# A change to a kernel

A Trainium2 kernel in Tile. Each change is traced through the code before it is run; then its result is given, and at the end why.

## The inputs

From the reference program:

~~~python
D_MODEL = 2048
BATCH = 1
SEQ = 256
DEPTH = 1
SSM_WIDTH = D_MODEL // 2
SSM_GROUP = 16
SSM_GROUPS = SSM_WIDTH // SSM_GROUP
SSM_STATE = 64
ATTN_WIDTH = D_MODEL - SSM_WIDTH
HEAD_DIM = 128
N_HEADS = ATTN_WIDTH // HEAD_DIM
DILATED_BRANCHES = ((128, 1), (512, 4), (2048, 16))
FFN_HIDDEN = ((8 * D_MODEL + 3 * 256 - 1) // (3 * 256)) * 256
IN_PROJ_WIDTH = SSM_WIDTH + 3 * ATTN_WIDTH
N_MOD = 6
DT_MIN = 1e-3
DT_MAX = 1e-1
NORM_EPS = 1e-6
MASK_VALUE = -1e30
GRID_W = 64
MEM_LEN = 256
EPS = 1e-6
NA_HEADS = 8
NA_HEAD_DIM = 128
NA_WIDTH = NA_HEADS * NA_HEAD_DIM
NA_ROWS_MAX = 8
NA_COLS = 16
MLA_HEADS = 8
MLA_Q_RANK = 512
MLA_KV_RANK = 256
MLA_NOPE_DIM = 128
MLA_ROPE_DIM = 64
MLA_V_DIM = 128
MLA_QK_DIM = MLA_NOPE_DIM + MLA_ROPE_DIM
MLA_WIDTH = MLA_HEADS * MLA_V_DIM
ROPE_THETA = 10000.0
Q_BLOCK = 128
D_MIX = NA_WIDTH + MLA_WIDTH
IN_WIDTH = 3 * NA_WIDTH + MLA_Q_RANK + MLA_KV_RANK + MLA_ROPE_DIM
X_HEADS = 4
X_HEAD_DIM = D_MODEL // X_HEADS
def setup_inputs(seed=0):
    out = dict(first_inputs(seed))
    for name, value in second_inputs(seed + 1).items():
        if name != "x":
            out[name + "_2"] = value
    return out
def setup_inputs(seed=0):
    import zlib
    import numpy as np
    out = dict(_drawn_inputs(seed))
    spreads = {}
    factors = {'norm1_w': 8.0,
     'ssm_a_re': 64.0,
     'ssm_a_im': 43.096,
     'ssm_log_dt': 60.272,
     'ssm_b_re': 60.352,
     'ssm_b_im': 64.0,
     'ssm_c_re': 60.232,
     'ssm_c_im': 64.0,
     'q_norm_w': 8.0,
     'k_norm_w': 8.0,
     'norm2_w': 7.186,
     'q_norm_2': 7.149,
     'kv_norm_2': 4.162,
     'na_out_norm_2': 5.143,
     'mla_out_norm_2': 5.336,
     'ln_mem_2': 8.0,
     'mem_norm_2': 8.0,
     'ln_ffn_2': 5.092,
     'final_norm_2': 8.068}
    for name, (base, spread) in spreads.items():
        noise = np.random.default_rng([zlib.crc32(name.encode()), seed]).standard_normal(out[name].shape)
        drawn = base * np.exp(spread * noise) if base else spread * noise
        out[name] = __import__('jax').numpy.asarray(drawn.astype(out[name].dtype))
    for name, factor in factors.items():
        out[name] = (out[name] * factor).astype(out[name].dtype)
    return out
~~~

## The kernel

This version passes the check below. Parts that the changes do not touch are left out, as marked.

~~~python
import math
from contextlib import ExitStack
import numpy as np
import concourse.bass as bass
import concourse.tile as tile
from concourse import mybir
from concourse.masks import make_identity
F32 = mybir.dt.float32
F32R = mybir.dt.float32r
AF = mybir.ActivationFunctionType
OP = mybir.AluOpType
AX = mybir.AxisListType
PSUM = bass.MemoryType.PSUM
DRAM = bass.MemoryType.DRAM
D = 2048
EPS = 1e-6
FG = 11
SECTIONS = ((0, 4), (4, 8), (8, 11))
NPAIR = 32
SP = 4
NSEC = NPAIR // SP
def _token_order():
    t = np.arange(256).reshape(2, 32, 4).transpose(0, 2, 1).reshape(256)
    return t
def _wtiles(w, cols=512):
    k, n = w.shape
    g = n // cols
    return np.ascontiguousarray(
        w.reshape(k // 512, 4, 128, g, cols).transpose(3, 0, 2, 1, 4))
def _pp(v):
    return np.ascontiguousarray(v.reshape(-1, 128).T)
def _vec_layout():
    names = (("c", 16), ("norm1_w", 16), ("norm2_w", 16), ("mem_norm_2", 16),
             ("ln_mix_2", 16), ("ln_mem_2", 16), ("ln_ffn_2", 16), ("q_norm_w", 1),
             ("k_norm_w", 1), ("q_norm_2", 4), ("kv_norm_2", 2), ("na_out_norm_2", 8),
             ("mla_out_norm_2", 8))
    out, o = {}, 0
    for n, k in names:
        out[n] = (o, k)
        o += k
    return out, o
VEC, NVEC = _vec_layout()
# ... lines 43 to 63 left out
def layout(inp):
# ... lines 65 to 77 left out
    a["w_out"] = _wtiles(g["w_out"][0])
# ... lines 79 to 102 left out
    def state(v):
        return v.reshape(32, 2, 64).transpose(1, 2, 0).reshape(128, 32)
    ldt = np.repeat(g["ssm_log_dt"][0].reshape(64, 1), 64, axis=1)
    dd = np.tile(g["ssm_d"][0].reshape(32, 32).T, (4, 1))
# ... lines 107 to 119 left out
def unlayout(o):
    t = o.reshape(4, 128, 2, 512).transpose(2, 1, 0, 3).reshape(256, 2048)
    out = np.empty((1, 256, 2048), t.dtype)
    out[0, _token_order()] = t
    return out
class Core:
    NU = 49
    NU2 = 11
    NR, NW = 4, 4
    def __init__(self, ctx, tc):
        self.tc, self.nc = tc, tc.nc
        nc = self.nc
        def pool(name, **k):
            return ctx.enter_context(tc.tile_pool(name=name, bufs=1, **k))
# ... lines 134 to 136 left out
        self.n = 0
        self.ident = self.const([128, 128], "ident")
        make_identity(nc, self.ident)
        self.ones = self.const([128, 128], "ones")
        nc.gpsimd.memset(self.ones, 1.0)
        self.mhalf = self.const([128, 8], "mhalf")
        nc.gpsimd.memset(self.mhalf, -0.5)
    def nm(self, p="t"):
        self.n += 1
        return f"{p}{self.n}"
    def const(self, shape, name):
        return self.cp.tile(list(shape), F32, name=name)
    def unit(self, shape=(128, 512), dtype=F32):
        return self.up.tile(list(shape), dtype, name=self.nm("u"), tag="u", bufs=self.NU)
    def small(self, n=8):
        m = 8 if n <= 8 else 32
        t = self.sp.tile([128, m], F32, name=self.nm("s"), tag=f"s{m}", bufs=24 if m == 8 else 12)
        return t[:, :n]
    def pg(self):
        return self.pp.tile([128, 2, 512], F32, name=self.nm("g"), tag="g", bufs=2)
    def pm(self, shape=(128, 512)):
        return self.pp.tile(list(shape), F32, name=self.nm("m"), tag="m", bufs=4)
    def raw(self, src):
        shape = list(src.shape)
        r = self.wp.tile(shape, F32, name=self.nm("r"), tag="r", bufs=self.NR)
        self.nc.sync.dma_start(r, src)
        return r
    def split_tile(self, r, shared):
        nc = self.nc
        cols = r.shape[-1]
        out = []
        for i in range(2):
            h = self.wp.tile([128, 2, cols], F32R, name=self.nm("h"), tag="h", bufs=self.NW)
            l = self.wp.tile([128, 2, cols], F32R, name=self.nm("l"), tag="l", bufs=self.NW)
            nc.scalar.activation(h, r[:, 2 * i:2 * i + 2], AF.Copy)
            e = nc.gpsimd if i < shared else nc.vector
            e.tensor_tensor(l, r[:, 2 * i:2 * i + 2], h.bitcast(F32), op=OP.subtract)
            out.append((h, l))
        return out
    def mm3(self, ps, acts, parts, first, last):
        nc = self.nc
        h, l = parts
        n = h.shape[-1]
        for k, (ah, al) in enumerate(acts):
            for t in range(2):
                s = slice(t * 128, (t + 1) * 128)
                nc.tensor.matmul(ps[:, t, :n], al[:, s], h[:, k], start=first and k == 0, stop=False)
                nc.tensor.matmul(ps[:, t, :n], ah[:, s], h[:, k], start=False, stop=False)
        for k, (ah, al) in enumerate(acts):
            for t in range(2):
                s = slice(t * 128, (t + 1) * 128)
                nc.tensor.matmul(ps[:, t, :n], ah[:, s], l[:, k], start=False,
                                 stop=last and k == len(acts) - 1)
    def tr4(self, src, k):
        ps = self.pm((128, 2, 256))
        for j in range(2):
            for t in range(2):
                self.nc.tensor.transpose(ps[:, j, t * 128:(t + 1) * 128],
                                         src[t][:, (k + j) * 128:(k + j + 1) * 128], self.ident)
        return ps
    def acts2(self):
        return self.unit((128, 2, 256), F32R), self.unit((128, 2, 256), F32R)
    def chunks(self, src, n=4, w=None, ab=None):
        nc = self.nc
        out = []
        for k in range(0, n, 2):
            ps = self.tr4(src, k)
            h, l = self.acts2()
            if w is None and ab is None:
                self.split(ps, h, l)
            for j in range(2):
                if w is not None:
                    self.split(ps[:, j], h[:, j], l[:, j], w(k + j))
                elif ab is not None:
                    a, b = ab(k + j)
                    f = self.up.tile([128, 256], F32, name=self.nm("f"), tag="f", bufs=3)
                    nc.scalar.activation(h[:, j], ps[:, j], AF.Identity, scale=a, bias=b)
                    nc.vector.tensor_scalar(f, ps[:, j], a, b, op0=OP.mult, op1=OP.add)
                    nc.vector.tensor_tensor(l[:, j], f, h[:, j].bitcast(F32), op=OP.subtract)
                out.append((h[:, j], l[:, j]))
        return out
    def split(self, ps, h, l, w=None):
        nc = self.nc
        if w is None:
            nc.scalar.activation(h, ps, AF.Copy)
            nc.vector.tensor_tensor(l, ps, h.bitcast(F32), op=OP.subtract)
        else:
            nc.scalar.activation(h, ps, AF.Copy, scale=w)
            nc.vector.scalar_tensor_tensor(l, ps, w, h.bitcast(F32), op0=OP.mult, op1=OP.subtract)
    def plain(self, src, w=1.0):
        out = []
        for k in (0, 2):
            ps = self.tr4(src, k)
            o = self.unit((128, 2, 256))
            self.nc.scalar.activation(o, ps, AF.Copy, scale=w)
            out.append(o)
        return out
    def sumsq(self, src, acc):
        n = src.shape[-1]
        j = self.up.tile([128, 512], mybir.dt.bfloat16, name=self.nm("j"), tag="junk", bufs=1)
        self.nc.scalar.activation(j[:, :n], src, AF.Square, accum_out=acc)
    def rstd(self, ss, n, width, out=None):
        nc = self.nc
        r = self.small(n) if out is None else out
        m = self.small(n)
        nc.vector.tensor_scalar(m, ss, 1.0 / width, EPS, op0=OP.mult, op1=OP.add)
        nc.gpsimd.tensor_tensor(r, m, self.mhalf[:, :n], op=OP.pow)
        return r
    def row_rstd(self, ss, out=None):
        t = self.small(2)
        self.nc.vector.tensor_reduce(t, ss, axis=AX.X, op=OP.add)
        return self.rstd(t, 2, float(D), out)
    def softmax(self, src, scale):
        nc = self.nc
        nm, sm, r = self.small(2), self.small(2), self.small(2)
        nc.vector.tensor_reduce(nm, src, axis=AX.X, op=OP.max, negate=True)
        if scale != 1.0:
            nc.vector.tensor_scalar(nm, nm, scale, None, op0=OP.mult)
        p = self.unit((128, 2, 256))
        for t in range(2):
            nc.scalar.activation(p[:, t], src[:, t], AF.Exp, bias=nm[:, t:t + 1], scale=scale,
                                 accum_out=sm[:, t:t + 1])
        nc.vector.reciprocal(r, sm)
        nc.gpsimd.tensor_tensor(p, p, r.unsqueeze(2).to_broadcast([128, 2, 256]), op=OP.mult)
        return p
    def flip(self, p):
        nc = self.nc
        ps = self.pm((128, 2, 256))
        for t in range(2):
            for s in range(2):
                nc.tensor.transpose(ps[:, s, t * 128:(t + 1) * 128], p[:, t, s * 128:(s + 1) * 128],
                                    self.ident)
        pt = self.unit((128, 2, 256))
        nc.scalar.activation(pt, ps, AF.Copy)
        return pt
    def values(self, ps, v, c, pt):
        for s in range(2):
            self.nc.tensor.matmul(ps, v[s][:, c * 128:(c + 1) * 128], pt[:, s], start=s == 0, stop=s == 1)
class Flow:
    def __init__(self, k):
        self.k = k
        self.order, self.fed, self.loaded = [], 0, []
        self.tasks = []
        self.ready = []
        self.main = None
        self.share, self.nth = (0,), 0
    def add(self, task, rate=1):
        self.tasks.append([task, rate, 0.0])
        return self.tasks[-1]
    def step(self):
        for e in list(self.tasks):
            e[2] += e[1]
            while e[2] >= 1:
                e[2] -= 1
                try:
                    next(e[0])
                except StopIteration:
                    self.tasks.remove(e)
                    break
    def until(self, cond):
        n = 0
        while not cond():
            self.step()
            n += 1
            assert n < 500, "nothing left that could bring it about"
    def feed(self, ahead):
        while self.fed < len(self.order) and len(self.loaded) < ahead:
            self.loaded.append(self.k.raw(self.order[self.fed][1]))
            self.fed += 1
    def run(self, main, other, tick):
        k = self.k
        next(main)
        for g in other.values():
            next(g)
        prev = None
        for kind, _ in self.order:
            self.feed(k.NR)
            r = self.loaded.pop(0)
            if kind != "w":
                other[kind].send(r)
                continue
            parts = k.split_tile(r, self.share[self.nth % len(self.share)])
            self.nth += 1
            if prev is not None:
                main.send(prev)
                self.step()
                tick()
            prev = parts
        try:
            main.send(prev)
        except StopIteration:
            pass
        self.until(lambda: not self.tasks)
def drain(s):
    for _ in s:
        pass
def pipeline(gens):
    live, gens = [], list(gens)
# ... lines 335 to 345 left out
class Ssm:
    def __init__(self, k, a, pool):
        self.k, self.a, self.pool = k, a, pool
        nc = k.nc
        self.p = pool.tile([128, 4, 32], F32, name="ssm_p")
        nc.sync.dma_start(self.p, a["ssm_p"])
        self.i32 = pool.tile([128, 32], F32, name="i32")
        nc.gpsimd.tensor_copy(self.i32, k.ident[:, 0:32])
        for q in range(1, 4):
            nc.gpsimd.tensor_tensor(self.i32, self.i32, k.ident[:, 32 * q:32 * q + 32], op=OP.add)
        self.sec = {}
        self.done = self.complete = -1
        self.late = None
    def params(self):
        k, nc = self.k, self.k.nc
        V = nc.vector
        NA = 7
        keep = lambda n: k.cp.tile([128, 32], F32, name=n)
        tmp = lambda: k.small(32)
        wide = lambda: k.up.tile([128, NA * 32], F32, name=k.nm("q"), tag="u", bufs=k.NU)
        def tt(a, b, op, out=None):
            o = (tmp if a.shape[-1] == 32 else wide)() if out is None else out
            V.tensor_tensor(o, a, b, op=op)
            return o
        def ts(a, s1, op0, s2=None, op1=None, out=None):
            o = (tmp if a.shape[-1] == 32 else wide)() if out is None else out
            if s2 is None:
                V.tensor_scalar(o, a, float(s1), None, op0=op0)
            else:
                V.tensor_scalar(o, a, float(s1), float(s2), op0=op0, op1=op1)
            return o
        def stt(a, s1, b, op0, op1):
            o = (tmp if a.shape[-1] == 32 else wide)()
            V.scalar_tensor_tensor(o, a, float(s1), b, op0=op0, op1=op1)
            return o
        are, aim, ldt = self.p[:, 0], self.p[:, 1], self.p[:, 2]
        base = k.cp.tile([128, 32], F32, name="base_e")
# ... lines 383 to 385 left out
        def exp(x):
            p = tmp()
            nc.gpsimd.tensor_tensor(p, base, x, op=OP.pow)
            c = ts(x, -100.0, OP.max, corr, OP.mult)
            c = tt(c, p, OP.mult)
            return tt(p, c, OP.add)
# ... lines 392 to 412 left out
        r2 = tt(r, r, OP.mult)
        yield
        def poly(cs):
            o = ts(r2, cs[0], OP.mult, cs[1], OP.add)
            for c in cs[2:]:
                o = tt(o, r2, OP.mult)
                o = ts(o, c, OP.add)
            return o
        f = math.factorial
        s = poly([1.0 / f(9), -1.0 / f(7), 1.0 / f(5), -1.0 / f(3)])
        s = tt(s, r2, OP.mult)
        s = tt(s, r, OP.mult)
        s = tt(s, r, OP.add)
        yield
        c = poly([-1.0 / f(10), 1.0 / f(8), -1.0 / f(6), 1.0 / f(4), -0.5])
        c = tt(c, r2, OP.mult)
        c = ts(c, 1.0, OP.add)
        yield
        ab = stt(kq, -1.0, kq, OP.mult, OP.max)
        ck = ts(ab, -1.0, OP.mult, 1.0, OP.add)
        sk = ts(ab, -1.0, OP.mult, 2.0, OP.add)
        sk = tt(sk, kq, OP.mult)
        sn = k.cp.tile([128, NA * 32], F32, name="sn")
        cs = k.cp.tile([128, NA * 32], F32, name="cs")
# ... lines 437 to 459 left out
    def prep(self, s):
        k, nc, pool = self.k, self.k.nc, self.pool
        G, A = nc.gpsimd, nc.scalar
# ... lines 463 to 465 left out
        def small():
            return pool.tile([128, 2, SP, 32], F32, name=k.nm("v"), tag="v32", bufs=3)
        def bb(x, n):
            return x[:, pr].unsqueeze(1).unsqueeze(3).to_broadcast([128, 2, SP, n])
        def cmul(o, a, b, n, conj=False):
            u, v = small()[:, :, :, :n], small()[:, :, :, :n]
            G.tensor_tensor(u, a, bb(b[0], n), op=OP.mult)
            G.tensor_tensor(v, a, bb(b[1], n), op=OP.mult)
            G.tensor_tensor(o[:, 0], u[:, 0], v[:, 1], op=OP.add if conj else OP.subtract)
            G.tensor_tensor(o[:, 1], u[:, 1], v[:, 0], op=OP.subtract if conj else OP.add)
        yield
        X = pool.tile([128, 2, SP, 4, 32], F32, name=k.nm("X"), tag="X", bufs=1)
        cmul(X[:, :, :, 3], bc[:, 0:2], self.z, 32)
        yield
        for j in (2, 1, 0):
            cmul(X[:, :, :, j], X[:, :, :, j + 1], self.abar, 32)
            if j == 2:
                self.finish()
            yield
        while self.done < s - 1:
            yield
        C = pool.tile([128, 2, SP, 5, 32], F32, name=k.nm("C"), tag="C", bufs=2)
        A.activation(C[:, 0, :, 0], bc[:, 2], AF.Copy)
        A.activation(C[:, 1, :, 0], bc[:, 3], AF.Copy, scale=-1.0)
        for j in range(4):
            cmul(C[:, :, :, j + 1], C[:, :, :, j], self.abar, 32, True)
            yield
        xt = [k.unit((128, SP, 128)) for _ in range(2)]
        for i in range(2):
            ps = k.pm((128, SP, 128))
            for j in range(SP):
                nc.tensor.transpose(ps[:, j], X[:, i, j].rearrange("p a b -> p (a b)"), k.ident)
            A.activation(xt[i], ps, AF.Copy)
        yield
        E = k.unit((128, 2, SP, 64))
# ... lines 501 to 514 left out
        T = k.unit((128, SP, 128))
# ... lines 516 to 520 left out
        self.late = (s, xt, C, T, E, m4, rep, dI)
    def finish(self):
        if self.late is None:
            return
        k, nc = self.k, self.k.nc
        s, xt, C, T, E, m4, rep, dI = self.late
        self.late = None
        ps = k.pm((128, SP, 4, 32))
        for j in range(SP):
            for i in range(2):
                nc.tensor.matmul(ps[:, j].rearrange("p a b -> p (a b)"),
                                 rep[i][:, j].rearrange("p a b -> p (a b)"),
                                 C[:, i, j, 0:4].rearrange("p a b -> p (a b)"), start=i == 0, stop=False)
            nc.tensor.matmul(ps[:, j, 0], k.ident, dI[:, j], start=False, stop=True)
        for q in range(4):
            r = slice(32 * q, 32 * q + 32)
            nc.scalar.activation(T[r, :, 32 * q:128].rearrange("p a (t c) -> p a t c", c=32),
                         ps[r, :, 0:4 - q], AF.Copy)
        self.sec[s] = (xt, C, T, E, m4)
    def run(self, s, u4, ytok):
        k, nc = self.k, self.k.nc
        V, G = nc.vector, nc.gpsimd
        xt, C, T, E, m4 = self.sec.pop(s)
        unit = lambda: k.unit((128, 2, SP, 64))
        S = k.pm((128, 2, SP, 64))
        for i in range(2):
            for q in range(SP):
                nc.tensor.matmul(S[:, i, q], xt[i][:, q], u4[:, q], start=True, stop=True)
        eb = [E[:, i].unsqueeze(1).to_broadcast([128, 2, SP, 64]) for i in range(2)]
        fl = lambda t: t.rearrange("p i a b -> p (i a b)")
        a, b, c = unit(), unit(), unit()
        V.tensor_tensor(a, S, eb[0], op=OP.mult)
        V.tensor_tensor(b, S, eb[1], op=OP.mult)
        V.tensor_tensor(a[:, 0], a[:, 0], b[:, 1], op=OP.add)
        V.tensor_tensor(a[:, 1], a[:, 1], b[:, 0], op=OP.subtract)
        V.tensor_tensor_scan(fl(b), fl(m4), fl(a), initial=0.0, op0=OP.mult, op1=OP.add)
        yield
        V.tensor_tensor(a, b, eb[0], op=OP.mult)
        V.tensor_tensor(c, b, eb[1], op=OP.mult)
        V.tensor_tensor(a[:, 0], a[:, 0], c[:, 1], op=OP.subtract)
        V.tensor_tensor(a[:, 1], a[:, 1], c[:, 0], op=OP.add)
        yield
        ps = k.pm((128, SP, 64))
        for q in range(SP):
            nc.tensor.matmul(ps[:, q], T[:, q], u4[:, q], start=True, stop=False)
            for i in range(2):
                nc.tensor.matmul(ps[:, q, 1:64], C[:, i, q, 1:5].rearrange("p a b -> p (a b)"),
                                 a[:, i, q, 0:63], start=False, stop=i == 1)
        self.done = s
        y4 = self.pool.tile([128, SP, 64], F32, name=k.nm("y"), tag="y4", bufs=2)
        nc.scalar.activation(y4, ps, AF.Gelu_apprx_tanh)
        yield
        for h in range(2):
            V.transpose(ytok[h].rearrange("p (a b) -> p a b", b=32), y4[:, :, 32 * h:32 * h + 32])
        self.complete = s
        yield
def build(ctx, tc, A, out):
    nc = tc.nc
    V, S, G, PE, SY = nc.vector, nc.scalar, nc.gpsimd, nc.tensor, nc.sync
    ctx.enter_context(tc.manual_schedule())
    k = Core(ctx, tc)
    fl = Flow(k)
    unit, keep = k.unit, lambda n, m=2: k.const([128, m], n)
    pool2 = []
    def unit2(shape=(128, 512)):
        return pool2[0].tile(list(shape), F32, name=k.nm("w"), tag="u2", bufs=k.NU2)
    vec = k.const([128, NVEC], "vec")
    S.dma_start(vec, A["vec"])
    mem = [[unit() for _ in range(2)] for _ in range(4)]
    def load_mem(gs):
        for g in gs:
            for t in range(2):
                SY.dma_start(mem[g][t], A["mem"][g][:, t])
    def v(n, i, m=1):
        return vec[:, VEC[n][0] + i:VEC[n][0] + i + m]
    W = fl.order
    def tiles(name, g, kbs):
        return [("w", A[name][g, kb]) for kb in kbs]
    def ada_tiles(*halves):
        return [("a", A["w_ada"][h, kb]) for h in halves for kb in range(8)]
    def mixed(ws, as_, lag=0):
        n, m = len(ws) - lag, len(as_)
        j = 0
        for i, w in enumerate(ws):
            W.append(w)
            while j < m and j * n < (i + 1) * m:
                W.append(as_[j])
                j += 1
        W.extend(as_[j:])
    R4 = range(4)
    mixed(sum([tiles("w_xk", g, R4) for g in R4] + [tiles("w_xv", g, R4) for g in R4], []),
          ada_tiles(2, 0, 3, 1), 3)
    PROJ = (("u", 0), ("q", 2), ("k", 4), ("v", 6), ("u", 1), ("q", 3), ("k", 5), ("v", 7))
    ADA = ada_tiles(4, 5, 8, 9, 6, 7)
    mixed(sum([tiles("w_in", g, R4) for _, g in PROJ], [])
          + sum([tiles("w_out", g, (2, 3)) for g in R4], [])
          + sum([tiles("w_glu", g, (0, 1)) for g in (0, 1)], [])
          + sum([tiles("w_out", g, (0, 1)) for g in R4], []), ADA, 3)
    def ffn_tiles(wg, wu, wd):
        ws = []
        for a, b in SECTIONS:
            for f in range(a, b):
                ws += tiles(wg, f, R4) + tiles(wu, f, R4)
            for g in R4:
                ws += tiles(wd, g, range(a, b))
        return ws
    f1 = ffn_tiles("wg1", "wu1", "wd1")
    mixed(f1[:32], ada_tiles(10, 11))
    W.extend(f1[32:])
    QKV = [(n, g) for g in (0, 1) for n in range(3)]
    for n, g in QKV[:3]:
        W.extend(tiles("w_qkv2", 2 * n + g, R4))
    W.extend(tiles("w_cq", 0, R4) + tiles("w_ckv", 0, R4))
    for n, g in QKV[3:]:
        W.extend(tiles("w_qkv2", 2 * n + g, R4))
    W.extend(tiles("w_ukv", 0, (0,)) + tiles("w_ukv", 1, (0,)))
    for g in (0, 2, 1):
        W.extend(tiles("w_uq", g, (0,)))
    for i in range(2):
        for g in R4:
            W.extend(tiles("w_out2", g, (2 * i, 2 * i + 1)))
    for g in R4:
        W.extend(tiles("w_xq", g, R4))
    XO = [(0, (0, 1, 2)), (1, (0, 1, 2)), (0, (3,)), (1, (3,)), (2, R4), (3, R4)]
    for g, kbs in XO:
        W.extend(tiles("w_xo", g, kbs))
    W.extend(ffn_tiles("wg2", "wu2", "wd2"))
    open_ps = {}
    def group(acts, done, kbs, key=None, first=True, last=True):
        ps = open_ps.pop(key) if not first else k.pg()
        for i, kb in enumerate(kbs):
            parts = yield
            fl.until(lambda: kb in acts)
            for j in range(2):
                k.mm3(ps, acts[kb][2 * j:2 * j + 2], parts[j], first and i == 0 and j == 0,
                      last and i == len(kbs) - 1 and j == 1)
        if last:
            fl.add(done(ps))
        else:
            open_ps[key] = ps
    def tok(ps, r=None, n=512):
        o = [unit() for _ in range(2)]
        for t in range(2):
            S.activation(o[t][:, :n], ps[:, t, :n], AF.Copy, scale=1.0 if r is None else r[:, t:t + 1])
        return o
    def row_stats(src, ss, g):
        for t in range(2):
            k.sumsq(src[t], ss[:, t, g:g + 1])
    new_ss = lambda name: k.const([128, 2, 4], name)
    x = [[None, None] for _ in R4]
    def load_x(g):
        for t in range(2):
            x[g][t] = unit()
            S.dma_start(x[g][t], A["x"][g][:, t])
    cond = k.const([128, 16], "cond")
    S.activation(cond, v("c", 0, 16), AF.Silu)
    cnt = k.const([128, 384], "cnt")
    rope = k.const([128, 2, 2, 32], "rope")
    wqk = k.const([128, 1], "wqk")
    V.tensor_tensor(wqk, v("q_norm_w", 0), v("k_norm_w", 0), op=OP.mult)
    V.tensor_scalar(wqk, wqk, 128.0 ** -0.5, None, op0=OP.mult)
    mk = [k.dp.tile([128, 4, 256], F32, name=f"mk{g}") for g in R4]
    mv = [k.dp.tile([128, 2, 512], F32, name=f"mv{g}") for g in R4]
    r_mem, r1 = keep("r_mem"), keep("r1")
    m_acts = {}
    ss_mem, ss1 = new_ss("ss_mem"), new_ss("ss1")
    def s_mem():
        for gs in ((0, 1), (2, 3)):
            load_mem(gs)
            for g in gs:
                m_acts[g] = k.chunks(mem[g], w=lambda j: v("mem_norm_2", 4 * g + j))
            fl.feed(1)
        yield
        for g in R4:
            row_stats(mem[g], ss_mem, g)
            if g % 2:
                yield
        mem.clear()
        k.row_rstd(ss_mem, r_mem)
    def keys(g):
        def done(ps):
            o = tok(ps, r_mem)
            yield
            kt = k.plain(o)
            yield
            for i in range(2):
                SY.dma_start(mk[g][:, 2 * i:2 * i + 2], kt[i])
        return done
    def vals(g):
        def done(ps):
            o = tok(ps, r_mem)
            yield
            for t in range(2):
                SY.dma_start(mv[g][:, t], o[t])
        return done
    md = {i: k.const([128, 16], f"mod{i}") for i in (0, 1, 3, 4)}
    gate = {2: [], 5: []}
    def s_ada():
        for h in (2, 0, 3, 1, 4, 5, 8, 9, 6, 7, 10, 11):
            acc = k.up.tile([128, 1024], F32, name=k.nm("acc"), tag="acc", bufs=2)
            G.memset(acc, 0.0)
            S.dma_start(acc[0:1], A["b_ada"][:, h * 1024:h * 1024 + 1024])
            for kb in range(8):
                r = yield
                for j in range(2):
                    V.scalar_tensor_tensor(acc, r[:, j], cond[:, 2 * kb + j:2 * kb + j + 1], acc,
                                           op0=OP.mult, op1=OP.add)
            fl.add(ada_end(h // 2, h % 2, acc))
        yield
    def ada_end(i, half, acc):
        if i in gate:
            yield
            for j in range(2):
                ps = k.pm()
                PE.matmul(ps, k.ones, acc[:, 512 * j:512 * j + 512], start=True, stop=True)
                row = (unit if i == 2 else unit2)()
                S.activation(row, ps, AF.Copy)
                gate[i].append(row)
            return
        yield
        ps = k.pm((128, 8))
        for j in range(8):
            PE.matmul(ps[:, j:j + 1], acc[:, j * 128:(j + 1) * 128], k.ones[:, 0:1], start=True, stop=True)
        o = md[i][:, 8 * half:8 * half + 8]
        if i in (1, 4):
            w = v("norm1_w" if i == 1 else "norm2_w", 8 * half, 8)
            V.scalar_tensor_tensor(o, ps, 1.0, w, op0=OP.add, op1=OP.mult)
        else:
            V.tensor_copy(o, ps)
        got.add((i, half))
        yield
    got = set()
    def scaled(g, r):
        xs = [unit() for _ in range(2)]
        for t in range(2):
            S.activation(xs[t], x[g][t], AF.Copy, scale=r[:, t:t + 1])
        return xs
    def modulate(xs, g, i):
        return k.chunks(xs, ab=lambda j: (md[i + 1][:, 4 * g + j:4 * g + j + 1],
                                          md[i][:, 4 * g + j:4 * g + j + 1]))
    acts1 = {}
    def s_norm1():
        for _ in range(8):
            yield
        for g in R4:
            load_x(g)
        S.dma_start(cnt, A["cnt1"])
        S.dma_start(rope, A["rope"].rearrange("p (a b c) -> p a b c", a=2, b=2))
        for _ in range(4):
            yield
        for g in R4:
            row_stats(x[g], ss1, g)
            yield
        k.row_rstd(ss1, r1)
        yield
        for g in R4:
            xs = scaled(g, r1)
            x[g] = [None, None]
            while (0, g // 2) not in got or (1, g // 2) not in got:
                yield
            acts1[g] = modulate(xs, g, 0)
            yield
    U4 = {}
    qT, kT, vt, rq = {}, {}, {}, {}
    def heads_rstd(o, out=None):
        ss = k.small(8)
        for t in range(2):
            for h in R4:
                k.sumsq(o[t][:, h * 128:(h + 1) * 128], ss[:, 4 * t + h:4 * t + h + 1])
        return k.rstd(ss, 8, 128.0, out)
    def done_u(g):
        def done(ps):
            o = tok(ps)
            for s in R4:
                u4 = unit((128, SP, 64))
                for t in range(2):
                    V.transpose(u4[:, :, 32 * t:32 * t + 32],
                                o[t][:, 128 * s:128 * s + 128].rearrange("p (a b) -> p a b", b=32))
                U4[4 * g + s] = u4
            yield
        return done
    def done_q(g):
        def done(ps):
            o = tok(ps)
            yield
            q = k.plain(o, wqk)
            rq[g] = heads_rstd(o, keep(f"rq{g}", 8))
            qT[2 * g], qT[2 * g + 1] = q
            yield
        return done
    def done_k(g):
        def done(ps):
            o = tok(ps)
            r = heads_rstd(o)
            yield
            for t in range(2):
                for h in R4:
                    ov = o[t][:, 128 * h:128 * h + 128]
                    S.activation(ov, ov, AF.Copy, scale=r[:, 4 * t + h:4 * t + h + 1])
            yield
            kT[2 * g], kT[2 * g + 1] = k.plain(o)
            yield
        return done
    def done_v(g):
        def done(ps):
            vt[g] = tok(ps)
            yield
        return done
    mix = {0: [], 1: [], 2: [], 3: []}
    mixed_acts = {}
    pair = {}
    def head1(h):
# ... lines 833 to 837 left out
        ps = k.pm((128, 384))
        PE.matmul(ps[:, 0:128], q[:, 0:128], kk[:, 0:128], start=True, stop=True)
        PE.matmul(ps[:, 128:384], q[:, 128:256], kk, start=True, stop=True)
        nm, sm, r = k.small(2), k.small(2), k.small(2)
        p = unit((128, 384))
        for t, c in enumerate(cols):
            V.scalar_tensor_tensor(p[:, c], ps[:, c], rq[h // 4][:, 4 * t + h % 4:4 * t + h % 4 + 1],
                                   b[:, c], op0=OP.mult, op1=OP.add)
            V.tensor_reduce(nm[:, t:t + 1], p[:, c], axis=AX.X, op=OP.max, negate=True)
            S.activation(p[:, c], p[:, c], AF.Exp, bias=nm[:, t:t + 1])
        yield
# ... lines 849 to 855 left out
        ps = k.pm((128, 384))
        for i in range(3):
            PE.transpose(ps[:, i * 128:(i + 1) * 128], p[:, i * 128:(i + 1) * 128], k.ident)
        pt = unit((128, 384))
        S.activation(pt, ps, AF.Copy)
        yield
        o = k.pm((128, 256))
        vv = [vt[h // 4][s][:, (h % 4) * 128:(h % 4 + 1) * 128] for s in range(2)]
        PE.matmul(o[:, 0:128], vv[0], pt[:, 0:128], start=True, stop=True)
        PE.matmul(o[:, 128:256], vv[0], pt[:, 128:256], start=True, stop=False)
        PE.matmul(o[:, 128:256], vv[1], pt[:, 256:384], start=False, stop=True)
        if h % 2 == 0:
            pair[0] = k.acts2()
        hh, ll = pair[0]
        k.split(o, hh[:, h % 2], ll[:, h % 2])
        mix[2 + h // 4].append((hh[:, h % 2], ll[:, h % 2]))
        if h % 4 == 3:
            mixed_acts[2 + h // 4] = mix[2 + h // 4]
        yield
    def s_heads1():
        for g in range(2):
            while g not in vt or 2 * g + 1 not in kT or 2 * g + 1 not in qT:
                yield
            yield from pipeline([head1(h) for h in range(4 * g, 4 * g + 4)])
    ssm_scope = ExitStack()
    ssm = Ssm(k, A, ssm_scope.enter_context(tc.tile_pool(name="ssm", bufs=1)))
    ytok = {}
    glu_acts = {}
    def s_prep():
        yield from ssm.params()
        for s in range(NSEC):
            yield from ssm.prep(s)
        for _ in range(3):
            yield
        ssm.finish()
    def s_run():
        for s in range(NSEC):
            while s not in U4 or s not in ssm.sec:
                yield
            if s % 4 == 0:
                ytok[s // 4] = [unit() for _ in range(2)]
            y = [ytok[s // 4][t][:, 128 * (s % 4):128 * (s % 4) + 128] for t in range(2)]
            yield from ssm.run(s, U4.pop(s), y)
            if s % 4 == 3:
                glu_acts[s // 4] = k.chunks(ytok[s // 4])
    def done_glu(g):
        def done(ps):
            m = [unit() for _ in range(2)]
            for t in range(2):
                S.activation(m[t], ps[:, t], AF.Sigmoid)
                V.tensor_tensor(m[t], m[t], ytok[g][t], op=OP.mult)
            yield
            mixed_acts[g] = k.chunks(m)
            if g == 1:
                ytok.clear()
            yield
        return done
    ss2, ss3 = new_ss("ss2"), new_ss("ss3")
    r2, r3 = keep("r2"), keep("r3")
    acts2, acts3 = {}, {}
    def add_gated(ps, g, i):
        for t in range(2):
            m = unit()
            V.tensor_tensor(m, ps[:, t], gate[i][g], op=OP.mult)
            V.tensor_tensor(x[g][t], x[g][t], m, op=OP.add)
    def out1(g, last):
        def done(ps):
            add_gated(ps, g, 2)
            if last:
                row_stats(x[g], ss2, g)
            yield
        return done
    def norm2():
        mixed_acts.clear()
        gate[2].clear()
        k.row_rstd(ss2, r2)
        for g in R4:
            acts2[g] = modulate(scaled(g, r2), g, 3)
            if g:
                yield
    def ffn(acts, rs, finish):
        for a, b in SECTIONS:
            hid = {}
            for f in range(a, b):
                sl = [unit2() for _ in range(2)]
                def done_g(ps, sl=sl):
                    for t in range(2):
                        S.activation(sl[t], ps[:, t], AF.Silu, scale=1.0 if rs is None else rs[:, t:t + 1])
                    yield
                def done_u(ps, sl=sl, f=f, hid=hid):
                    for t in range(2):
                        if rs is None:
                            V.tensor_tensor(sl[t], ps[:, t], sl[t], op=OP.mult)
                        else:
                            V.scalar_tensor_tensor(sl[t], ps[:, t], rs[:, t:t + 1], sl[t],
                                                   op0=OP.mult, op1=OP.mult)
                    yield
                    hid[f] = k.chunks(sl)
                    yield
                yield from group(acts, done_g, R4)
                yield from group(acts, done_u, R4)
            for g in R4:
                yield from group(hid, finish(g, b == FG), range(a, b))
            hid.clear()
    def fin1(g, last):
        def done(ps):
            add_gated(ps, g, 5)
            if last:
                row_stats(x[g], ss3, g)
                yield
                acts3[g] = k.chunks(x[g], w=lambda j: v("ln_mix_2", 4 * g + j))
                if g == 3:
                    k.row_rstd(ss3, r3)
                    gate[5].clear()
            yield
        return done
    q2T, k2T, v2 = {}, {}, {}
    def done_qkv(n, g):
        def done(ps):
            o = tok(ps, r3)
            yield
            if n == 2:
                v2[g] = o
            else:
                d = (q2T, k2T)[n]
                d[2 * g], d[2 * g + 1] = k.plain(o)
            yield
        return done
    def apply_rope(src, dst, nh, t):
        c = rope[:, 0, t].unsqueeze(1).to_broadcast([128, nh, 32])
        s = rope[:, 1, t].unsqueeze(1).to_broadcast([128, nh, 32])
        x1, x2 = src[:, :, 0:32], src[:, :, 32:64]
        a, b = unit2((128, nh, 32)), unit2((128, nh, 32))
        G.tensor_tensor(a, x1, c, op=OP.mult)
        G.tensor_tensor(b, x2, s, op=OP.mult)
        G.tensor_tensor(dst[:, :, 0:32], a, b, op=OP.subtract)
        a, b = unit2((128, nh, 32)), unit2((128, nh, 32))
        V.tensor_tensor(a, x1, s, op=OP.mult)
        V.tensor_tensor(b, x2, c, op=OP.mult)
        V.tensor_tensor(dst[:, :, 32:64], a, b, op=OP.add)
    lat = {}
    cq_acts = {}
    def done_cq(ps):
        o = tok(ps, r3)
        ss = k.small(2)
        for t in range(2):
            k.sumsq(o[t], ss[:, t:t + 1])
        lat["rq"] = k.rstd(ss, 2, 512.0, keep("r_cq"))
        yield
        cq_acts[0] = k.chunks(o, w=lambda j: v("q_norm_2", j))
        yield
# ... lines 1007 to 1019 left out
        ps = k.tr4([e.rearrange("p a b -> p (a b)") for e in kp], 0)
# ... lines 1021 to 1025 left out
        def done(ps):
            o = tok(ps, lat["rq"])
            if g == 2:
                d = [unit() for _ in range(2)]
                for t in range(2):
                    apply_rope(o[t].rearrange("p (a b) -> p a b", a=8),
                               d[t].rearrange("p (a b) -> p a b", a=8), 8, t)
                o = d
                yield
            yield
            a, b = k.plain(o)
            if g < 2:
                qnT[2 * g], qnT[2 * g + 1] = a, b
            else:
                qrT[0], qrT[1] = a, b
            yield
        return done
    def done_ukv(i, g):
        def done(ps):
            o = tok(ps, lat["rkv"])
            yield
            if i == 0:
                knT[2 * g], knT[2 * g + 1] = k.plain(o)
            else:
                v3[g] = o
            yield
        return done
# ... lines 1053 to 1055 left out
    def head_out(i, h, pt, vv, c, wname):
        ps = k.pm((128, 256))
# ... lines 1058 to 1068 left out
        else:
            s = k.up.tile([128, 256], F32, name=k.nm("f"), tag="f", bufs=3)
# ... lines 1071 to 1085 left out
        ps = k.pm((128, 2, 256))
# ... lines 1087 to 1097 left out
        ps = k.pm((128, 2, 256))
# ... lines 1099 to 1107 left out
    def s_heads2():
        for g in range(2):
            while g not in v2 or 2 * g + 1 not in k2T or 2 * g + 1 not in q2T:
                yield
            yield from pipeline([head_na(h) for h in range(4 * g, 4 * g + 4)])
        while 3 not in qnT or 1 not in qrT or 3 not in knT or 1 not in v3 or "kr" not in lat:
            yield
        yield from pipeline([head_mla(h) for h in range(8)])
# ... lines 1116 to 1119 left out
        def done(ps):
            while ("r", i) not in sq:
                yield
            for t in range(2):
                V.scalar_tensor_tensor(x[g][t], ps[:, t], sq["r", i][:, t:t + 1], x[g][t],
                                       op0=OP.mult, op1=OP.add)
            if i == 1:
                row_stats(x[g], ss4, g)
                yield
                acts4[g] = k.chunks(x[g], w=lambda j: v("ln_mem_2", 4 * g + j))
                if g == 3:
                    k.row_rstd(ss4, r4)
            yield
        return done
    def done_xq(h):
        def done(ps):
            kt = [unit((128, 2, 256)) for _ in range(2)]
            vv = [unit() for _ in range(2)]
            for i in range(2):
                S.dma_start(kt[i], mk[h][:, 2 * i:2 * i + 2])
                S.dma_start(vv[i], mv[h][:, i])
            o = tok(ps, r4)
            yield
            q = k.plain(o)
            yield
            ps = k.pm((128, 2, 256))
            for t in range(2):
                for c in R4:
                    PE.matmul(ps[:, t], q[c // 2][:, c % 2, t * 128:(t + 1) * 128], kt[c // 2][:, c % 2],
                              start=c == 0, stop=c == 3)
            p = k.softmax(ps, 512.0 ** -0.5)
            yield
            pt = k.flip(p)
            yield
            xa = []
            for n in range(2):
                o = k.pm((128, 2, 256))
                for c in range(2):
                    k.values(o[:, c], vv, 2 * n + c, pt)
                hh, ll = k.acts2()
                k.split(o, hh, ll)
                xa += [(hh[:, c], ll[:, c]) for c in range(2)]
            x_acts[h] = xa
            yield
        return done
    def out3(g):
        def done(ps):
            for t in range(2):
                V.tensor_tensor(x[g][t], ps[:, t], x[g][t], op=OP.add)
            row_stats(x[g], ss5, g)
            yield
            acts5[g] = k.chunks(x[g], w=lambda j: v("ln_ffn_2", 4 * g + j))
            if g == 3:
                k.row_rstd(ss5, r5)
            yield
        return done
    def fin2(g, last):
        def done(ps):
            for t in range(2):
                V.tensor_tensor(x[g][t], ps[:, t], x[g][t], op=OP.add)
            if last:
                row_stats(x[g], ss6, g)
            yield
        return done
    fn = []
    def main():
        prep = fl.add(s_prep(), 2)
        fl.add(s_norm1())
        yield from group(m_acts, keys(0), R4)
        fl.share = (1,)
        for g in (1, 2, 3):
            yield from group(m_acts, keys(g), R4)
        for g in R4:
            yield from group(m_acts, vals(g), R4)
        m_acts.clear()
        fl.share = (1, 0)
        prep[1] = 2.5
        fl.add(s_run())
        fl.add(s_heads1())
        done = {"u": done_u, "q": done_q, "k": done_k, "v": done_v}
        for n, g in PROJ:
            yield from group(acts1, done[n](g % 2), R4)
        acts1.clear()
        for g in R4:
            load_x(g)
        for g in R4:
            yield from group(mixed_acts, out1(g, False), (2, 3))
        fl.share = (1,)
        for g in range(2):
            yield from group(glu_acts, done_glu(g), (0, 1))
        glu_acts.clear()
        for g in R4:
            yield from group(mixed_acts, out1(g, True), (0, 1))
        fl.until(lambda: not fl.tasks)
        ssm_scope.close()
        pool2.append(ctx.enter_context(tc.tile_pool(name="pool2", bufs=1)))
        fl.share = (0,)
        fl.add(norm2())
        yield from ffn(acts2, None, fin1)
        acts2.clear()
        for n, g in QKV[:3]:
            yield from group(acts3, done_qkv(n, g), R4)
        fl.add(s_heads2())
        yield from group(acts3, done_cq, R4)
        yield from group(acts3, done_ckv, R4)
        for n, g in QKV[3:]:
            yield from group(acts3, done_qkv(n, g), R4)
        acts3.clear()
        for i in range(2):
            parts = yield
            fl.until(lambda: "ckv" in lat)
            for g in range(2):
                ps = k.pg()
                k.mm3(ps, lat["ckv"], parts[g], True, True)
                fl.add(done_ukv(i, g)(ps))
        for g in (0, 2, 1):
            yield from group(cq_acts, done_uq(g), (0,))
        for i in range(2):
            for g in R4:
                yield from group(y_acts, out2(i, g), (2 * i, 2 * i + 1))
        for g in R4:
            yield from group(acts4, done_xq(g), R4)
        acts4.clear()
        seen = set()
        for g, kbs in XO:
            last = 3 in kbs
            yield from group(x_acts, out3(g), kbs, g, g not in seen, last)
            seen.add(g)
        x_acts.clear()
        for g in R4:
            fn.append(unit2())
            S.dma_start(fn[g], A["fnorm"][:, 512 * g:512 * g + 512].to_broadcast([128, 512]))
        yield from ffn(acts5, r5, fin2)
    mem_task = s_mem()
    next(mem_task)
    fl.add(mem_task)
    fl.run(main(), {"a": s_ada()}, lambda: None)
    k.row_rstd(ss6, r6)
    for g in R4:
        for t in range(2):
            o = unit2()
            V.scalar_tensor_tensor(o, x[g][t], r6[:, t:t + 1], fn[g], op0=OP.mult, op1=OP.mult)
            SY.dma_start(out[g][:, t], o)
def kernel(**inputs):
# ... lines 1264 to 1268 left out
    for name, a in arrays.items():
        aps[name] = nc.dram_tensor(f"in_{name}_dram", a.shape, mybir.dt.from_np(a.dtype),
                                   kind="ExternalInput").ap()
    out = nc.dram_tensor("out_0_dram", (4, 128, 2, 512), F32, kind="ExternalOutput").ap()
# ... lines 1273 to 1279 left out
~~~

## The check

Each version is built for the chip and then run in the instruction-level simulator with its race detector on. The run must end, and the outputs must be finite and agree with the reference within bounds. A version can fail by a data race, a semaphore race, a deadlock, NaN or inf, wrong values, a read of memory that it has not written, or a refusal by the build. The simulator fills memory that was never written with NaN and refuses most reads of bytes that still belong to an earlier tile. Tile gives a tile its slot at its first write; tiles of one tag take their slots in the order in which the code first writes them, while other ready work may be reordered; a deadlock over slots is found when the kernel is built.

## Change 1, to the kernel above

~~~diff
--- before.py
+++ after.py
@@ -187,20 +187,23 @@
                 s = slice(t * 128, (t + 1) * 128)
                 nc.tensor.matmul(ps[:, t, :n], ah[:, s], l[:, k], start=False,
                                  stop=last and k == len(acts) - 1)
-    def tr4(self, src, k):
+    def tr4(self, src, k, dg=None):
         ps = self.pm((128, 2, 256))
         for j in range(2):
             for t in range(2):
-                self.nc.tensor.transpose(ps[:, j, t * 128:(t + 1) * 128],
-                                         src[t][:, (k + j) * 128:(k + j + 1) * 128], self.ident)
+                o, i = ps[:, j, t * 128:(t + 1) * 128], src[t][:, (k + j) * 128:(k + j + 1) * 128]
+                if dg is None:
+                    self.nc.tensor.transpose(o, i, self.ident)
+                else:
+                    self.nc.tensor.matmul(o, i, dg[t], start=True, stop=True)
         return ps
     def acts2(self):
         return self.unit((128, 2, 256), F32R), self.unit((128, 2, 256), F32R)
-    def chunks(self, src, n=4, w=None, ab=None):
+    def chunks(self, src, n=4, w=None, ab=None, dg=None):
         nc = self.nc
         out = []
         for k in range(0, n, 2):
-            ps = self.tr4(src, k)
+            ps = self.tr4(src, k, dg)
             h, l = self.acts2()
             if w is None and ab is None:
                 self.split(ps, h, l)
@@ -479,9 +482,8 @@
         yield
         for j in (2, 1, 0):
             cmul(X[:, :, :, j], X[:, :, :, j + 1], self.abar, 32)
-            if j == 2:
-                self.finish()
-            yield
+            yield
+        self.finish()
         while self.done < s - 1:
             yield
         C = pool.tile([128, 2, SP, 5, 32], F32, name=k.nm("C"), tag="C", bufs=2)
@@ -553,12 +555,13 @@
         V.tensor_tensor(b, S, eb[1], op=OP.mult)
         V.tensor_tensor(a[:, 0], a[:, 0], b[:, 1], op=OP.add)
         V.tensor_tensor(a[:, 1], a[:, 1], b[:, 0], op=OP.subtract)
+        yield
         V.tensor_tensor_scan(fl(b), fl(m4), fl(a), initial=0.0, op0=OP.mult, op1=OP.add)
-        yield
         V.tensor_tensor(a, b, eb[0], op=OP.mult)
         V.tensor_tensor(c, b, eb[1], op=OP.mult)
         V.tensor_tensor(a[:, 0], a[:, 0], c[:, 1], op=OP.subtract)
         V.tensor_tensor(a[:, 1], a[:, 1], c[:, 0], op=OP.add)
+        yield
         yield
         ps = k.pm((128, SP, 64))
         for q in range(SP):
@@ -569,6 +572,7 @@
         self.done = s
         y4 = self.pool.tile([128, SP, 64], F32, name=k.nm("y"), tag="y4", bufs=2)
         nc.scalar.activation(y4, ps, AF.Gelu_apprx_tanh)
+        yield
         yield
         for h in range(2):
             V.transpose(ytok[h].rearrange("p (a b) -> p a b", b=32), y4[:, :, 32 * h:32 * h + 32])
@@ -613,7 +617,7 @@
     PROJ = (("u", 0), ("q", 2), ("k", 4), ("v", 6), ("u", 1), ("q", 3), ("k", 5), ("v", 7))
     ADA = ada_tiles(4, 5, 8, 9, 6, 7)
     mixed(sum([tiles("w_in", g, R4) for _, g in PROJ], [])
-          + sum([tiles("w_out", g, (2, 3)) for g in R4], [])
+          + sum([tiles("w_out", g, (kb,)) for kb in (2, 3) for g in R4], [])
           + sum([tiles("w_glu", g, (0, 1)) for g in (0, 1)], [])
           + sum([tiles("w_out", g, (0, 1)) for g in R4], []), ADA, 3)
     def ffn_tiles(wg, wu, wd):
@@ -683,22 +687,25 @@
     mv = [k.dp.tile([128, 2, 512], F32, name=f"mv{g}") for g in R4]
     r_mem, r1 = keep("r_mem"), keep("r1")
     m_acts = {}
+    got = set()
     ss_mem, ss1 = new_ss("ss_mem"), new_ss("ss1")
     def s_mem():
-        for gs in ((0, 1), (2, 3)):
-            load_mem(gs)
-            for g in gs:
-                m_acts[g] = k.chunks(mem[g], w=lambda j: v("mem_norm_2", 4 * g + j))
-            fl.feed(1)
-        yield
+        load_mem((0, 1))
+        fl.feed(1)
+        load_mem((2, 3))
+        for g in R4:
+            m_acts[g] = k.chunks(mem[g], w=lambda j: v("mem_norm_2", 4 * g + j))
+            if g:
+                yield
         for g in R4:
             row_stats(mem[g], ss_mem, g)
-            if g % 2:
-                yield
         mem.clear()
         k.row_rstd(ss_mem, r_mem)
+        got.add("r_mem")
     def keys(g):
         def done(ps):
+            while "r_mem" not in got:
+                yield
             o = tok(ps, r_mem)
             yield
             kt = k.plain(o)
@@ -738,6 +745,7 @@
                 gate[i].append(row)
             return
         yield
+        yield
         ps = k.pm((128, 8))
         for j in range(8):
             PE.matmul(ps[:, j:j + 1], acc[:, j * 128:(j + 1) * 128], k.ones[:, 0:1], start=True, stop=True)
@@ -749,14 +757,13 @@
             V.tensor_copy(o, ps)
         got.add((i, half))
         yield
-    got = set()
     def scaled(g, r):
         xs = [unit() for _ in range(2)]
         for t in range(2):
             S.activation(xs[t], x[g][t], AF.Copy, scale=r[:, t:t + 1])
         return xs
-    def modulate(xs, g, i):
-        return k.chunks(xs, ab=lambda j: (md[i + 1][:, 4 * g + j:4 * g + j + 1],
+    def modulate(xs, g, i, dg=None):
+        return k.chunks(xs, dg=dg, ab=lambda j: (md[i + 1][:, 4 * g + j:4 * g + j + 1],
                                           md[i][:, 4 * g + j:4 * g + j + 1]))
     acts1 = {}
     def s_norm1():
@@ -889,15 +896,25 @@
             yield
         ssm.finish()
     def s_run():
-        for s in range(NSEC):
-            while s not in U4 or s not in ssm.sec:
-                yield
-            if s % 4 == 0:
-                ytok[s // 4] = [unit() for _ in range(2)]
-            y = [ytok[s // 4][t][:, 128 * (s % 4):128 * (s % 4) + 128] for t in range(2)]
-            yield from ssm.run(s, U4.pop(s), y)
-            if s % 4 == 3:
-                glu_acts[s // 4] = k.chunks(ytok[s // 4])
+        live, s = [], 0
+        while live or s < NSEC:
+            for e in list(live):
+                try:
+                    next(e)
+                except StopIteration:
+                    live.remove(e)
+            if s < NSEC and s in U4 and s in ssm.sec and len(live) < 2:
+                if s % 4 == 0:
+                    ytok[s // 4] = [unit() for _ in range(2)]
+                y = [ytok[s // 4][t][:, 128 * (s % 4):128 * (s % 4) + 128] for t in range(2)]
+                live.append(ssm.run(s, U4.pop(s), y))
+                next(live[-1])
+                s += 1
+            for i in range(2):
+                if ssm.complete >= 4 * i + 3 and i not in glu_acts:
+                    yield
+                    glu_acts[i] = k.chunks(ytok[i])
+            yield
     def done_glu(g):
         def done(ps):
             m = [unit() for _ in range(2)]
@@ -913,14 +930,14 @@
     ss2, ss3 = new_ss("ss2"), new_ss("ss3")
     r2, r3 = keep("r2"), keep("r3")
     acts2, acts3 = {}, {}
-    def add_gated(ps, g, i):
+    def add_gated(ps, g, i, e=V):
         for t in range(2):
             m = unit()
             V.tensor_tensor(m, ps[:, t], gate[i][g], op=OP.mult)
-            V.tensor_tensor(x[g][t], x[g][t], m, op=OP.add)
+            e.tensor_tensor(x[g][t], x[g][t], m, op=OP.add)
     def out1(g, last):
         def done(ps):
-            add_gated(ps, g, 2)
+            add_gated(ps, g, 2, V if last else G)
             if last:
                 row_stats(x[g], ss2, g)
             yield
@@ -929,8 +946,11 @@
         mixed_acts.clear()
         gate[2].clear()
         k.row_rstd(ss2, r2)
+        dg = [unit2((128, 128)) for _ in range(2)]
+        for t in range(2):
+            V.tensor_scalar(dg[t], k.ident, r2[:, t:t + 1], None, op0=OP.mult)
         for g in R4:
-            acts2[g] = modulate(scaled(g, r2), g, 3)
+            acts2[g] = modulate(x[g], g, 3, dg)
             if g:
                 yield
     def ffn(acts, rs, finish):
@@ -1193,7 +1213,7 @@
             yield from group(m_acts, vals(g), R4)
         m_acts.clear()
         fl.share = (1, 0)
-        prep[1] = 2.5
+        prep[1] = 3
         fl.add(s_run())
         fl.add(s_heads1())
         done = {"u": done_u, "q": done_q, "k": done_k, "v": done_v}
@@ -1202,8 +1222,9 @@
         acts1.clear()
         for g in R4:
             load_x(g)
-        for g in R4:
-            yield from group(mixed_acts, out1(g, False), (2, 3))
+        for kb in (2, 3):
+            for g in R4:
+                yield from group(mixed_acts, out1(g, False), (kb,))
         fl.share = (1,)
         for g in range(2):
             yield from group(glu_acts, done_glu(g), (0, 1))
~~~

### Trace

1. Hunks in order.
 - `tr4`/`chunks`: optional `dg`; the four transposes become matmuls into the same `pm` bank.
 - `prep`: `self.finish()` moves from after `j == 2` to after the loop.
 - `run`: the scan moves behind a yield; two more yields (`a`, `b`, `c`, `y4`).
 - `w_out` weight order becomes kb-major for kb 2, 3.
 - `s_mem`: both loads first, stats last; `got.add("r_mem")`; `keys` waits for it; `got` is defined earlier.
 - `ada_end`: one more yield on the `md` path (tag `acc`, 2 slots).
 - `modulate`: `dg` parameter.
 - `s_run`: up to two live runs.
 - `add_gated`: second add on engine `e`; `out1` uses G when not last.
 - `norm2`: `dg` diagonals in tag `u2`, no `scaled`.
 - `main`: prep rate 3, and `out1` groups kb-major.

2. `tr4` with `dg`. `nc.tensor.matmul(o, i, dg[t], start=True, stop=True)` computes `i.T @ dg[t]`. With i = `x[g][t]` [128 tokens, 128 channels] and dg = ident times r2 per row, element (c, tok) is x[tok, c]·r2[tok]. That equals a transpose of the old `scaled` tile. All operands are fp32 in SBUF and the output is 128 fp32 columns of a [128, 2, 256] tile, one 2 KiB bank. Do four `start=True` in one bank hurt each other? The Trainium skill's PSUM page says `first_mm` clears written-bits, not data, and each block here is one complete group on its own columns. None accumulates later, so the data stand.

3. Who writes `dg`? `V.tensor_scalar(dg[t], k.ident, r2[:, t:t + 1], None, op0=OP.mult)` fills all 128 columns, after `k.row_rstd(ss2, r2)` and before `modulate`. The [P, 1] scalar is fp32, which VectorE takes. `unit2` needs `pool2[0]`; `pool2.append(...)` precedes `fl.add(norm2())`, and the generator body starts only at a step after that. Tag `u2` has 11 slots: dg takes 2, the four gate-5 rows 4, and one `sl` pair 2. The first `ffn` group needs acts2 for kb 0 to 3, so norm2 has emitted its last dg read before its `done_g`. Slots suffice. `x[g]` is read by the matmuls and rewritten later by `fin1`; Tile orders that.

4. `md` values for norm2. ADA order is h = 4, 5, 8, 9, 6, 7, so h = 7 finishes last. `ada_end` now runs to its matmul on the third step. `fl.until(lambda: not fl.tasks)` stands before `fl.add(norm2())`, so they are written. For norm1 the loop `while (0, g // 2) not in got ...` covers the delay.

5. `acc` has 2 slots: is acc of h+2 cleared before `ada_end(h)` is emitted? In the first mix n = 29 and m = 32, so 8 "a" tiles span about seven "w" tiles, one step each. In the second, n = 49 and m = 48. The end needs three steps and seven or more are available. In the third mix the first reuse is behind the `until` of step 4 as well. This closes.

6. `s_mem`. The first `next` loads all eight mem tiles, chunks g = 0 and 1, and yields at g = 1. Step one makes g = 2, step two g = 3, step three the stats and `r_mem`. `mem[g]` is read before `mem.clear()`. `group(m_acts, keys(0), R4)` waits per kb. Can `keys(0)` hold its `pg` slot too long (2 slots)? `keys(0)` ends after four weight tiles and the steps among them, at least three; `r_mem` is there at about that time, long before `keys(2)` needs a third `pg`. `vals` has no wait, but it follows sixteen weight tiles. `got` is defined above both closures, and mixed strings and tuples are harmless in a set. Units here are 8 + 16 = 24, plus params' temporaries, as before the change.

7. `prep`/`finish`. Between the old and new place lie only `cmul` for j = 1 and 0, writing X and `v32` tiles. `rep`, `dI` and `m4` are created in left-out lines. X has one slot, and its new tile was already written before the old `finish()` place, so those extra writes take no new X slot. Does the chain stall? prep(s) calls `finish()`, setting `sec[s-1]`, before `while self.done < s - 1`. Run s-1 can then start and set `done`. For s = 0, done = -1 passes; at the end `s_prep` calls `finish()` for section 7. C has 2 slots, and C(s) follows done = s-1, so C(s-2) is read out.

8. `run` with the scan moved. `fl(b)` is written from `fl(a)` and `fl(m4)` one step later. The writes of `a` that the scan reads precede it, and S is read completely before the yield, so no `pm` slot stays held. `a`, `b`, `c` are per-call tiles.

9. `s_run` traced. First trip: live empty; once 0 is in U4 and sec, ytok[0] is made and run 0 starts. Run 1 needs `sec[1]`, set by prep(2), which follows the tail of prep(1), which waits for done = 0. At rate 3 that is four or so steps after done = 0, so overlap is at most the tail of run 0. `done` and `complete` remain monotone. y4 has 2 slots; y4(s)'s transpose is emitted before y4(s+2). Middle: complete = 3 triggers chunks of ytok[0], all four column blocks written. Last: complete = 7 is set while run 7 is still in `live`, so the check runs and `glu_acts[1]` is made.

10. Could `glu_acts.clear()` make the test `i not in glu_acts` fire again? After `glu_acts[1]` appears, one more step does the last recheck and the loop then ends. main still has two more `w_glu` tiles, each separated by `self.step()`, before the clear. It does not fire.

11. `out1` kb-major. W emits `tiles("w_out", g, (kb,)) for kb in (2, 3) for g in R4`; main loops kb then g. They match. Each group opens its own `pg` and its done is emitted at the following step, so two slots suffice. x is added twice, then a third time in the last pass; the sum is the same up to rounding. G's add reads x and m, both SBUF; only V reads PSUM, consistent with the Trainium skill's ban on GpSimd in PSUM. `gate[2]` comes from the first 16 ADA tiles, long before.

12. Tag `u`, 49 slots: can more than 49 be live? A rough count near the end of PROJ is acts1 16, gate 4, first mixed 4, q/k/v 6, waiting U4 about 5, two sections about 8, a run's 3, ytok 2: about 48, before tok and head transients. The added yields hold `a` and U4 somewhat longer, while rate 3 shortens the gap between sections, kb-major order frees mixed_acts[2] earlier, and norm2 drops two `scaled` units per g. Left-out lines of prep and head1 prevent an exact total, and the estimate assumes q/k/v of group 0 are released. The sum can neither be shown to exceed 49 nor closed exactly. It remains the one open risk, a slot deadlock.

13. Weighing. Indices, weight order, operand rules and first writes all close. The riskiest new access is the matmul against `dg`, closed by `V.tensor_scalar(dg[t], k.ident, r2[:, t:t + 1], ...)` before `modulate`. The residual doubt is deadlock over tag `u`, possible rather than shown. The forecast is a pass.

Verdict before the run: it passes the check (chance of passing: 77 in 100).

### Result

The version passed the check.

## Why change 1 passed

A near version read memory that it had not written, or went out of bounds:

~~~text
RuntimeError: Attempt to read data for sbuf tensor r_mem_108 (id: 22) accessed memory that's uninitialized
~~~

From that version to this one:

~~~diff
--- before.py
+++ after.py
@@ -688,4 +688,5 @@
     r_mem, r1 = keep("r_mem"), keep("r1")
     m_acts = {}
+    got = set()
     ss_mem, ss1 = new_ss("ss_mem"), new_ss("ss1")
     def s_mem():
@@ -699,10 +700,11 @@
         for g in R4:
             row_stats(mem[g], ss_mem, g)
-            if g % 2:
-                yield
         mem.clear()
         k.row_rstd(ss_mem, r_mem)
+        got.add("r_mem")
     def keys(g):
         def done(ps):
+            while "r_mem" not in got:
+                yield
             o = tok(ps, r_mem)
             yield
@@ -756,5 +758,4 @@
         got.add((i, half))
         yield
-    got = set()
     def scaled(g, r):
         xs = [unit() for _ in range(2)]
~~~

The easiest break is `tok(ps, r_mem)` in `keys(0)` being emitted before `k.row_rstd(ss_mem, r_mem)`, the only write of `r_mem`. Tile can order a read only behind a write already in the code's order.

After `s_mem`'s first `next`, step 1 makes chunks g = 2 and step 2 chunks g = 3. Each of the first three weight tiles sent to `main` is followed by one `self.step()`. The fourth send adds `keys(0)`, whose body first runs in step 4.

In the near version, `if g % 2: yield` split the stats: g = 0, 1 in step 3, g = 2, 3 in step 4, `row_rstd` in step 5. `mem_task` comes first in `fl.tasks`, but in step 4 it stops one yield short, and `keys(0)` then reads. The message names exactly that tensor: `r_mem_108`, "uninitialized".

Without that yield, stats, `row_rstd` and `got.add("r_mem")` all fall in step 3, one step ahead. `while "r_mem" not in got: yield` holds the order if the count shifts; by this count it does not turn here. The kernel before the change also reached `row_rstd` in step 3.

The deciding rule, no read before a write, comes from the check and the message. A simulator pass settles nothing about the chip.

The trace in hindsight. The forecast was right. Step 6 decided it: it puts `r_mem` in the third step. It then tests `pg` slots, and says only that `r_mem` is there "at about that time". Recounted: written in step 3, first read in step 4, so the margin is one step. It does not ask whether the read could come first, and step 13 ranks the `dg` matmul as riskiest instead.

Step 12's sum over tag `u` was a guess resting on left-out lines of `prep` and `head1`; the pass settles that the build found no slot deadlock there. Step 7 also rested on left-out lines for `rep`, `dI` and `m4`.

To carry over. When a change adds yields before a statistic is written in a step-driven schedule, count the steps up to the write and up to its first reader in the code's order, and look for an explicit wait on that write.
